# A change to a kernel

A Trainium2 kernel in raw Bass. Each change is traced through the code before it is run; then its result is given, and at the end why.

## The inputs

From the reference program:

~~~python
D_MODEL = 1024
BATCH = 1
SEQ = 256
DEPTH = 2
GRID_W = 64
CTX_LEN = 256
N_EVEN = (DEPTH + 1) // 2
N_ODD = DEPTH // 2
MIX_WIDTH = D_MODEL
DA_HEADS = 4
DA_DK = 64
DA_DV = 2 * DA_DK
MLA_HEADS = 4
MLA_NOPE = 128
MLA_ROPE = 64
MLA_V = 128
MLA_Q_LORA = 256
MLA_KV_LORA = 128
EV_IN = 3 * DA_HEADS * 2 * DA_DK + MLA_Q_LORA + MLA_KV_LORA + MLA_ROPE
NA_HEADS = 16
NA_DH = 64
NA_KH = 8
NA_KW = 16
D_FF = -(-8 * D_MODEL // (3 * 256)) * 256
ROPE_THETA = 10000.0
Q_BLOCK = 128
EPS = 1e-6
NEG_INF = -1e30
CHUNK = 64
PE_DIM = 256
M_HEADS = 4
M_DK = 256
M_DV = 256
M_QK = M_HEADS * M_DK
M_V = M_HEADS * M_DV
CONV_K = 4
R_HEADS = 4
R_DK = 256
R_DV = 512
R_QK = R_HEADS * R_DK
R_V = R_HEADS * R_DV
ROPE_BASE = 10000.0
D_FF_2 = 4 * D_MODEL
IN_SIZES = (M_QK, M_QK, M_V, M_V, M_HEADS, M_HEADS, R_QK, R_QK, R_V, R_V, D_MODEL, D_MODEL)
N_IN = M_QK * 2 + M_V * 2 + M_HEADS * 2 + R_QK * 2 + R_V * 2 + D_MODEL * 2
F_GATE_OFFSET = M_QK * 2 + M_V * 2 + M_HEADS
def setup_inputs(seed=0):
    out = dict(first_inputs(seed))
    for name, value in second_inputs(seed + 1).items():
        if name != "x":
            out[name + "_2"] = value
    return out
def setup_inputs(seed=0):
    import zlib
    import numpy as np
    out = dict(_drawn_inputs(seed))
    spreads = {}
    factors = {'da_q_g': 5.784,
     'da_k_g': 5.042,
     'da_lq1': 200.0,
     'da_lk1': 3.212,
     'da_lq2': 3.305,
     'mla_q_a_g': 8.0,
     'mla_kv_a_g': 5.48,
     'mla_q_g': 8.0,
     'mla_k_g': 8.0,
     'mla_kr_g': 8.0,
     'na_q_g': 8.0,
     'na_k_g': 8.0,
     'na_rpb': 5.832,
     'conv_b_2': 8.0,
     'm_norm_g_2': 3.234,
     'r_norm_g_2': 3.182,
     'b_ff2_2': 3.392,
     'norm3_g_2': 21.02,
     'b_ff1_2': 3.148}
    for name, (base, spread) in spreads.items():
        noise = np.random.default_rng([zlib.crc32(name.encode()), seed]).standard_normal(out[name].shape)
        drawn = base * np.exp(spread * noise) if base else spread * noise
        out[name] = __import__('jax').numpy.asarray(drawn.astype(out[name].dtype))
    for name, factor in factors.items():
        out[name] = (out[name] * factor).astype(out[name].dtype)
    return out
~~~

## The kernel

This version passes the check below. Parts that the changes do not touch are left out, as marked.

~~~python
import itertools
from contextlib import ExitStack
import numpy as np
import concourse.bass as bass
from concourse import mybir
ALU = mybir.AluOpType
ACT = mybir.ActivationFunctionType
F32 = mybir.dt.float32
F32R = mybir.dt.float32r
AX_X = mybir.AxisListType.X
P = 128
D = 1024
KD = D // P
SEQ = 256
TX = SEQ // P
GRID_W = 64
DA_H, DA_DK, DA_DV = 4, 64, 128
ML_H, ML_NOPE, ML_ROPE, ML_V = 4, 128, 64, 128
ML_QL, ML_KVL = 256, 128
ML_QK = ML_NOPE + ML_ROPE
NA_H, NA_DH, NA_KH, NA_KW = 16, 64, 8, 16
# ... lines 22 to 29 left out
NC_ = 512
KC = 4
CHUNK = KC * NC_
# ... lines 33 to 38 left out
MOD_SEQ = [(l, j) for l in range(2) for part in MOD_PARTS[l] for j in part]
# ... lines 40 to 42 left out
RING = 4
HI_RING = 3
# ... lines 45 to 53 left out
    at, out = 0, {}
# ... lines 55 to 66 left out
    half = DA_DK // 2
# ... lines 68 to 86 left out
class Event:
    def __init__(self, sem, name, plan):
        self.sem, self.name, self.plan, self.count = sem, name, plan, 0
    def now(self, *step, by=1):
        self.count += by
        self.plan[(self.name, step)] = self.count
        return self.sem, by
    def after(self, *step):
        return self.sem, self.plan.get((self.name, step), 1)
# ... lines 96 to 102 stand in the diff
    phases = {}
    da, mla, na = [], [], []
    for h in range(DA_H):
        for t in range(4):
            k0, nk = (0, 512) if t < TX else (256, 256)
            da.append(dict(scores=[[(v["dqT"][64 * i:64 * i + 64, h, t * P:(t + 1) * P],
                                     v["dkT"][64 * i:64 * i + 64, h, k0:k0 + nk])] for i in range(2)],
                           nk=nk, dv=DA_DV,
                           value=[v["zv"][:, (k0 // P) + j, h * 128:(h + 1) * 128] for j in range(nk // P)],
# ... lines 112 to 132 left out
def build_program(nc, plan, ins, out):
    x_d, ctx_d, chunks_d, cols_d, rows_d, tabs_d, modb_d, rel_d, brows_d, bgate_d, wgate_d, nrows_d, pT_d = ins
    ctx = ExitStack()
    with ctx:
# ... lines 137 to 154 left out
        wlo_, _ = place("w_lo", RING * CHUNK, F32R, raw_at)
        whi_, _ = place("w_hi", HI_RING * CHUNK, F32R)
        xhi_, xhi_at = place("x_hi", 4096, F32R)
        xlo_, xlo_at = place("x_lo", 4096, F32R)
        free_a, _ = place("free_a", 4096, F32, xhi_at)
        free_b, _ = place("free_b", 4096, F32, xlo_at)
        X_ = place("X", 4 * D)[0]
        X = X_[:, :].rearrange("p (w k t) -> p w k t", w=2, k=KD)
        xn_, xn_at = place("xn", 4 * D)
        xnr_, _ = place("xn_r", 4 * D, F32R, xn_at)
        G, g_at = place("G", 4096)
        G_r, _ = place("G_r", 4096, F32R, g_at)
        SCR, scr_at = place("SCR", 2048)
        SCR_r, _ = place("SCR_r", 2048, F32R, scr_at)
# ... lines 169 to 175 left out
        pT = place("pT", 512)[0]
# ... lines 177 to 180 left out
        stat = place("stat", 216)[0]
        small = place("small", 64)[0]
# ... lines 183 to 185 left out
        BIGR, _ = place("BIGR", n_big, F32R, big_at)
# ... lines 187 to 189 left out
        PS = ctx.enter_context(nc.psum_tensor("PS", [P, 8, 512], F32))
        def col(name):
            return colt[:, cs[name][0]:cs[name][1]]
        def row(name):
            return rowt[:, rs[name][0]:rs[name][1]]
        def tab(name, parts=P):
            return tabt[0:parts, ts[name][0]:ts[name][1]]
        ident = tab("ident")
        def pair_of(t, n, k):
            return tuple(a[:, 0:k * n].rearrange("p (k t) -> p k t", k=k) for a in t)
        hT = {4: pair_of((xhi_, xlo_), 512, KD), 2: pair_of((xhi_, xlo_), 256, KD)}
# ... lines 201 to 206 left out
        xn = xn_[:, :].rearrange("p (t d) -> p t d", t=4)
        big = lambda a, n: BIG[:, a:a + n]
        bigr = lambda a, n: BIGR[:, a:a + n]
        zq, zk, zv = (big(2048 * i, 2048).rearrange("p (t c) -> p t c", t=4) for i in range(3))
        zc = big(6144, 4 * EV_C).rearrange("p (t c) -> p t c", t=4)
# ... lines 212 to 220 stand in the diff
        v["krT"] = big(7936, 512)
# ... lines 222 to 232 stand in the diff
        v["nv"] = big(6144, 4096).rearrange("p (t c) -> p t c", t=4)
        v["nqT"] = pair_of((bigr(10240, 2048), SCR_r), 256, 8)
# ... lines 235 to 239 left out
        units = attention_units(v)
# ... lines 241 to 245 left out
        mv = free_a[:, 2048:4096].rearrange("p (t c) -> p t c", t=2)
# ... lines 247 to 269 left out
        stored = ev("stored")
        stored_s = ev("stored_s")
        squared = ev("squared")
        acted = ev("acted")
        turned = ev("turned")
        copied_v, copied_s = ev("copied_v"), ev("copied_s")
        x_ready, sums_ready, root_ready, normed = ev("x_ready"), ev("sums_ready"), ev("root_ready"), ev("normed")
# ... lines 277 to 283 left out
        pre_turn = ev("pre_turn")
        scored, max_ready, exp_ready, probs_ready = ev("scored"), ev("max_ready"), ev("exp_ready"), ev("probs_ready")
        probs_turned, probsT_ready, attended, y_out = ev("probs_turned"), ev("probsT_ready"), ev("attended"), ev("y_out")
        y_ready = ev("y_ready")
# ... lines 288 to 296 left out
        def copy_plan():
            plan_ = {}
            def add(key, nb, tiles, dst, width=P, kind="plain"):
# ... lines 300 to 313 stand in the diff
                add(("ym", l), 8, 2, parts(ymT), kind="parts")
                add(("yr", l), 16, 2, parts(yrT), kind="parts")
                add(("mg", l), 8, 2, parts(hT_b), kind="parts")
            return plan_
        copies = copy_plan()
# ... lines 319 to 327 stand in the diff
            return col(key[0])[:, key[1] * 8 + k:key[1] * 8 + k + 1]
        def hT_of(key):
# ... lines 330 to 338 left out
        def _(pe):
# ... lines 340 to 370 left out
            def tokens(pair):
                return lambda kt, t: tuple(a[:, kt, t * P:(t + 1) * P] for a in pair)
# ... lines 373 to 447 left out
            def updated(st, l):
                return lambda j, i: x_ready.after(st, l, j, i)
# ... lines 450 to 474 left out
                def between(kg):
                    if left and left.pop(0):
                        sum_of_squares(key, 2, True)
# ... lines 478 to 480 left out
                def between(kg):
                    hook = hooks.get(next(count))
                    if hook:
                        hook()
                return between
            def turn(key, nb, tiles, src, ready=None, b0=0):
                kind = copies[key][4]
                for b in range(b0, b0 + nb):
                    bank = turn_bank(key, b)
                    claim(bank)
                    for t in range(tiles):
                        if ready and b == b0:
                            pe.wait_ge(*ready(t))
                        mm = pe.transpose(PS[:, bank, t * P:(t + 1) * P], src(b, t), ident)
# ... lines 495 to 500 stand in the diff
                for b in range(nb):
                    bank = turn_bank(key, b)
# ... lines 503 to 509 left out
            def await_copies(key, nb):
                pe.wait_ge(*copied_v.after(key, (nb - 1) // 2 * 2))
                if nb > 1:
# ... lines 513 to 523 stand in the diff
                    for i, mats in enumerate(d["scores"]):
                        for m, (a, b) in enumerate(mats):
                            mm = pe.matmul(PS[:, s + i, 0:d["nk"]], a, b, start=m == 0, stop=m == len(mats) - 1)
# ... lines 527 to 562 stand in the diff
                def scores(u):
                    s = pair_banks(u)[0]
                    claim(s, s + 1)
                    for x, y in ((0, 0), (0, 1), (1, 0)):
                        for i, (a, b) in enumerate(us[u]["scores"]):
                            mm = pe.matmul(PS[:, s + i, :], a[x], b[y], start=x == y, stop=x == 1, skip_group_check=True)
                    mm.then_inc(*scored.now("na", u))
                    reader[s] = reader[s + 1] = exp_ready.after("na", u)
                def turn_probs(u, i):
                    b = pair_banks(u)[1][i]
                    pe.wait_ge(*probs_ready.after("na", u, i))
                    claim(b)
                    for j in range(4):
                        keys = slice(j * P, (j + 1) * P)
                        mm = pe.transpose(PS[:, b, keys], probs["na"][:, u % 2, i, keys], ident)
                    mm.then_inc(*probs_turned.now("na", u, i))
                    reader[b] = probsT_ready.after("na", u, i)
# ... lines 580 to 639 left out
            def mod_end(l, part):
                mod_turn()
                reader[4] = mod_stored.after(l, part)
# ... lines 643 to 646 left out
            def lora(st, first, k_tiles, width):
                c, w = take_chunk(st, 0, 1)
                for t in range(4):
# ... lines 650 to 656 left out
                    ends(mm, c, st, 0, t)
# ... lines 658 to 697 stand in the diff
                tiles_of = ("ffn", l)
                first_u = 1 if l else 2
                n0 = 0
                for part, n in enumerate(FF_PARTS[l]):
                    project_feat("ffn_in", l, n, hT[tiles], n0=n0, tiles_of=tiles_of, between=between, width=width,
                                 freed=lambda j, i: (unit_acted if i < first_u else stored).after("ffn_in", l, j, i))
# ... lines 704 to 716 left out
            for _ in range(4):
# ... lines 718 to 726 stand in the diff
            root_of_squares(("mix", 1), 4)
            project_tok("od_q", 1, 2, KD, tokens(hT[4]), 1, tiles_of=("mix", 1))
            project_tok("od_kv", 1, 4, KD, tokens(hT[4]), 2)
            pe.wait_ge(*pre_turn.after("na"))
# ... lines 731 to 931 left out
        def _(act):
            def link(ins, e=act_chain, *key):
                ins.then_inc(*e.now(*key))
                act.wait_ge(e.sem, e.count)
# ... lines 936 to 938 left out
            def split_to(last):
                while state["split"] < min(last + 1, len(chunks)):
                    i = state["split"]
                    n = chunks[i]
                    state["split"] += 1
                    act.wait_ge(*w_in[n % RING].after(n))
                    if i >= HI_RING:
                        act.wait_ge(*projected.after("used", chunks[i - HI_RING]))
                    act.activation(w_hi[:, i % HI_RING, :], ring[:, n % RING, :], ACT.Copy).then_inc(*hi_ready.now(n))
# ... lines 948 to 953 left out
            def copy_turned(key, b0=0, nb=None):
# ... lines 955 to 962 stand in the diff
                        act.wait_ge(*turned.after(key, b))
                        act.activation(dst(b)[0], src, ACT.Copy).then_inc(*copied_s.now(key, b))
            def square(key, tiles, k):
                acc, _, sq = sums[tiles]
# ... lines 967 to 969 left out
                act.activation(dst.rearrange("p (w t) -> p w t", t=256), X[:, 0:tiles // 2, k, :],
                               ACT.Square).then_inc(*x_squared.now(key, k))
# ... lines 972 to 1014 left out
            def root(key, n, d):
# ... lines 1016 to 1046 stand in the diff
                def exps(u):
                    s = pair_banks(u)[0]
                    for i in range(2):
                        act.wait_ge(*max_ready.after("na", u, i))
                        if u >= 2:
                            act.wait_ge(*probs_turned.after("na", u - 2, i))
                        k = 2 * (u % 4) + i
                        act.activation(probs["na"][:, u % 2, i, :], PS[:, s + i, :], ACT.Exp,
                                       bias=stat[:, 192 + k:193 + k],
                                       accum_out=stat[:, 200 + k:201 + k]).then_inc(*exp_ready.now("na", u, i))
                    exp_ready.alias("na", u)
                def copy_probs(u):
                    for i, b in enumerate(pair_banks(u)[1]):
                        act.wait_ge(*probs_turned.after("na", u, i))
                        act.activation(probT[:, u % 2, i, :], PS[:, b, :], ACT.Copy).then_inc(*probsT_ready.now("na", u, i))
# ... lines 1062 to 1067 left out
            def modulation(n):
                act.wait_ge(*projected.after("mod", n))
                if n >= 4:
                    act.wait_ge(*mod_turned.after(n - 4))
                act.activation(mod_rows_of(n), PS[:, 5 + n % MOD_BANKS, :], ACT.Copy).then_inc(*mod_rows.now(n))
# ... lines 1073 to 1108 left out
            root("ckv", 4, 128)
            split_to(first_ev + 3)
# ... lines 1111 to 1158 stand in the diff
                square(("ffn", 0), 4, k)
                if k == 3:
# ... lines 1161 to 1314 left out
        def _(dve):
            def link(ins, e=vec_chain, *key):
                ins.then_inc(*e.now(*key))
                dve.wait_ge(e.sem, e.count)
# ... lines 1319 to 1321 left out
            def lo_to(last):
                while made[0] < min(last + 1, len(chunks)):
                    i = made[0]
                    made[0] += 1
                    c = chunks[i]
                    dve.wait_ge(*hi_ready.after(c))
                    dve.tensor_tensor(w_lo[:, c % RING, :], ring[:, c % RING, :], w_hi[:, i % HI_RING, :].bitcast(F32),
                                      ALU.subtract).then_inc(*lo_ready.now(c))
# ... lines 1330 to 1420 left out
            def group_rms(key, x4, sq, gains, by_act=False):
                rms_sums(key, x4, sq, by_act)
                rms_scale(key, x4, gains)
            def rope(x5, t, tmp):
# ... lines 1425 to 1434 left out
                dve.tensor_tensor(x1, a, b, ALU.subtract)
# ... lines 1436 to 1454 stand in the diff
                    link(dve.scalar_tensor_tensor(r, stat[:, o:o + 1], neg_lam, r, ALU.mult, ALU.mult))
# ... lines 1456 to 1479 stand in the diff
                    s = pair_banks(u)[0]
                    if u == len(us) // 2:
                        dve.wait_ge(*rel_in[1].after())
                    dve.wait_ge(*scored.after("na", u))
                    for i in range(2):
                        near = PS[:, s + i, 0:256]
                        link(dve.tensor_tensor(near, near, us[u]["bias"][:, i, :], ALU.add))
# ... lines 1487 to 1489 left out
                def norms(u):
                    for i in range(2):
                        o, r = 200 + 2 * (u % 4) + i, 208 + 2 * (u % 4) + i
                        dve.wait_ge(*exp_ready.after("na", u, i))
                        link(dve.reciprocal(stat[:, r:r + 1], stat[:, o:o + 1]))
                        p = probs["na"][:, u % 2, i, :]
                        dve.tensor_scalar(p, p, stat[:, r:r + 1], None, ALU.mult).then_inc(*probs_ready.now("na", u, i))
                def outs(u):
                    pair, q = us[u]["out"]
                    dve.wait_ge(*attended.after("na", u))
                    split([a[:, pair, q] for a in yT_na], PS[:, pair_banks(u)[2], 0:P]).then_inc(*y_out.now("na", u))
# ... lines 1501 to 1625 left out
            def ev_store(j):
                store("ev_in", 0, 1, 2, lambda j, g: ev_out[j][:, 2 * g:2 * g + 2, :], j)
# ... lines 1628 to 1633 stand in the diff
            group_rms("cq", zc[:, :, 0:256].unsqueeze(2), ev_scratch, [(0, 1, row("mla_q_a_g"))])
# ... lines 1635 to 1642 left out
            def da_rms(key, z, gain):
                by_head = z.rearrange("p t (g d) -> p t g d", d=64)
                for g in range(2):
# ... lines 1646 to 1652 stand in the diff
            ev_store(1)
# ... lines 1654 to 1696 stand in the diff
            swiglu(0, 4, ("mix", 1))
            norm_mod(("mix", 1), 4, 2, None, lambda k: lo_for("ffn_out", 0, 5) if k == 3 else None)
            store("od_q", 1, 2, 1, lambda j, g: nq[:, :, j * 512:(j + 1) * 512])
            dve.wait_ge(stored.sem, stored.count)
# ... lines 1701 to 1703 left out
            dve.wait_ge(stored.sem, stored.count)
# ... lines 1705 to 2002 left out
def weight_chunks(w):
    k, n = w.shape
    kg, nb = -(-k // (KC * P)), -(-n // NC_)
    full = np.zeros((kg * KC * P, nb * NC_), w.dtype)
    full[:k, :n] = w
    return full.reshape(kg, KC, P, nb, NC_).transpose(3, 0, 2, 1, 4).reshape(nb * kg, P, CHUNK)
# ... lines 2009 to 2020 left out
def lay_out(i):
    chunks = []
    mod_w = [weight_chunks(i["mod_w"][l]) for l in range(2)]
    mods = [mod_w[l][2 * j + kg][None] for l, j in MOD_SEQ for kg in range(2)]
    def mod_next(n):
        chunks.extend(mods[:n])
        del mods[:n]
    def among(weights, every):
        for n, w in enumerate(weights):
            chunks.append(w[None])
            if n % every == every - 1:
                mod_next(every)
    for l in range(2):
# ... lines 2034 to 2043 stand in the diff
        n0 = 0
        for n in FF_PARTS[l]:
# ... lines 2046 to 2063 left out
        for half in (slice(0, 2048), slice(2048, 4096)):
# ... lines 2065 to 2095 left out
    for _ in range(2):
        nc = bacc.Bacc("TRN2", target_bir_lowering=False, num_devices=1, dynamic_dma_scratch_size=2048)
        ins = [nc.dram_tensor(n + "_in", a.shape, F32, kind="ExternalInput").ap() for n, a in zip(NAMES, arrays)]
# ... lines 2099 to 2102 left out
~~~

## The check

Each version is built for the chip and then run in the instruction-level simulator with its race detector on. The run must end, and the outputs must be finite and agree with the reference within bounds. A version can fail by a data race, a semaphore race, a deadlock, NaN or inf, wrong values, a read of memory that it has not written, or a refusal by the build. The simulator fills memory that was never written with NaN and refuses most reads of bytes that still belong to an earlier tile. The race detector takes semaphore waits and drains, with what follows from them, as order. Queue order serves between TensorE's matmuls and transposes, except in the row-tile case below; on another engine it does not order a compute instruction's write after an earlier compute instruction's read, whatever the distance. It also counts as data races, when nothing orders them, two engines on one PSUM bank and 32-partition quadrant, reads included; two matmuls from different row tiles of one tiling mode into one bank and quadrant; and two Pool instructions in which different Q7 cores both read or both write the same 16 partitions, the cores being counted from each operand's start partition. A wait on an engine's compute instruction covers its earlier compute instructions. Most reads of SBUF or PSUM bytes last written under another tensor's name are refused, padding included.

## Change 1, to the kernel above

~~~diff
--- before.py
+++ after.py
@@ -96,7 +96,21 @@
     def alias(self, *step):
         self.plan[(self.name, step)] = self.count
 def attention_banks(ph, u):
-    return (2 + 2 * (u % 3), 0, 1, u % 3) if ph == "da" else (4 + u % 4, u % 2, 2 + u % 2, u % 4)
+    return (2 * (u % 2), 6, 7, u % 3) if ph == "da" else (4 + u % 2, 6, 7, u % 4)
+def attention_steps():
+    steps = [("da", 0), ("da", 1)]
+    d = 2
+    for m in range(4 * ML_H):
+        for _ in range(2 if m < 3 else 1):
+            if d < 4 * DA_H:
+                steps.append(("da", d))
+                d += 1
+        steps.append(("mla", m))
+    return steps
+def stat_cols(ph, u):
+    if ph == "mla":
+        return 176 + u % 4, 180 + u % 4, 184 + u % 4
+    return 192 + 2 * (u % 4), 200 + 2 * (u % 4), 212 + u % 4
 def pair_banks(u):
     return 4 + 2 * (u % 2), (0, 1), 2 + u % 2
 def attention_units(v):
@@ -212,9 +226,11 @@
         ev_out = [zc, zq, zk, zv]
         q_l0 = big(8448, 3072).rearrange("p (t c) -> p t c", t=4)
         k_l0, mv_l0 = (G[:, 2048 * i:2048 * i + 2048].rearrange("p (t h d) -> p t h d", t=4, h=4) for i in range(2))
-        v = {"zv": zv, "y4": xn, "mv": mv_l0}
-        v["dqT"] = free_b[:, 0:2048].rearrange("p (h t) -> p h t", h=4)
-        v["dkT"] = free_b[:, 2048:4096].rearrange("p (h t) -> p h t", h=4)
+        y4 = free_b[:, :].rearrange("p (t d) -> p t d", t=4)
+        y4T = pair_of((xhi_, xnr_), 512, KD)
+        v = {"zv": zv, "y4": y4, "mv": mv_l0}
+        v["dqT"] = xn_[:, 0:2048].rearrange("p (h t) -> p h t", h=4)
+        v["dkT"] = xn_[:, 2048:4096].rearrange("p (h t) -> p h t", h=4)
         v["qnT"] = big(0, 2048).rearrange("p (h t) -> p h t", h=4)
         v["knT"] = big(2048, 2048).rearrange("p (h t) -> p h t", h=4)
         v["qrT"] = big(6144, 1024).rearrange("p (h t) -> p h t", h=2)
@@ -222,11 +238,12 @@
         cT = pair_of((xnr_[:, 0:1536], xnr_[:, 1536:3072]), 512, 3)
         ev_scratch = xn_[:, 3072:4096]
         mod_row_bufs = [SCR[:, :], big(8192, 2048)]
+        uq_squares = [big(4096, 1536), SCR[:, 0:1536]]
         probs = {"da": free_a[:, 0:3072].rearrange("p (b i k) -> p b i k", b=3, i=2),
-                 "mla": free_a[:, 0:2048].rearrange("p (b i k) -> p b i k", b=4, i=1),
+                 "mla": G[:, 0:2048].rearrange("p (b i k) -> p b i k", b=4, i=1),
                  "na": big(0, 2048).rearrange("p (b i k) -> p b i k", b=2, i=2)}
         mix4 = free_a[:, 3072:4096].rearrange("p (b k) -> p b k", b=2)
-        probsT = {"da": SCR[:, 0:1024], "mla": free_a[:, 3072:4096], "na": X_[:, 2048:4096]}
+        probsT = {"da": SCR[:, 0:1024], "mla": SCR[:, 1024:2048], "na": X_[:, 2048:4096]}
         squares = free_b
         nq = big(0, 2048).rearrange("p (t c) -> p t c", t=2)
         nk_ = big(2048, 4096).rearrange("p (t c) -> p t c", t=4)
@@ -300,14 +317,14 @@
                 plan_[key] = (nb, tiles, width, dst, kind)
             def parts(pair):
                 return lambda b: (pair[0][:, b, :], pair[1][:, b, :])
-            add("daq", 4, 4, lambda b: v["dqT"][:, b, :])
-            add("dak", 4, 4, lambda b: v["dkT"][:, b, :])
+            add("daq", 4, 4, lambda b: v["dqT"][:, b, :], kind="one")
+            add("dak", 4, 4, lambda b: v["dkT"][:, b, :], kind="one")
             add("mlac", 3, 4, parts(cT), kind="parts")
             add("mlakr", 1, 4, lambda b: v["krT"])
             add("qn", 4, 4, lambda b: v["qnT"][:, b, :])
             add("qr", 2, 4, lambda b: v["qrT"][:, b, :])
             add("kn", 4, 4, lambda b: v["knT"][:, b, :])
-            add("y0", 8, 4, parts(hT[4]), kind="parts")
+            add("y0", 8, 4, parts(y4T), kind="parts")
             add("naq", 8, 2, parts(v["nqT"]), kind="parts")
             add("nak", 8, 4, parts(v["nkT"]), kind="parts")
             for l in range(2):
@@ -319,9 +336,14 @@
         def turn_bank(key, b):
             if key in ("mlac", "mlakr"):
                 return (4, 5, 7)[b]
+            if key in ("daq", "dak"):
+                return 6 + b % 2
+            if key == "y0":
+                return b % 4
             return (4, 5, 0, 1)[b % 4] if key[0] == "ym" else 4 + b % 4
         def mod_rows_of(n):
-            return mod_row_bufs[0 if n < 3 else 1][:, (n % 4) * 512:(n % 4) * 512 + 512]
+            at = (0, 512, 1536)[n] if n < 3 else (n % 4) * 512
+            return mod_row_bufs[0 if n < 3 else 1][:, at:at + 512]
         def gain_of(key, k):
             if key == "out":
                 return col("fin_g")[:, k:k + 1]
@@ -495,6 +517,8 @@
                     mm.then_inc(*turned.now(key, b))
                     if kind == "plain":
                         reader[bank] = (copied_s if b % 2 else copied_v).after(key, b)
+                    elif kind == "one":
+                        reader[bank] = copied_s.after(key, b)
                     else:
                         reader[bank] = copied_v.after(key, b)
             def turn_halves(key, nb, src):
@@ -513,11 +537,10 @@
                     pe.wait_ge(*copied_s.after(key, nb // 2 * 2 - 1))
             def copied(key, n=KD):
                 return lambda kg: copied_v.after(key, min(KC * kg + KC, n) - 1)
-            def attend(ph):
-                us = units[ph]
-                probT = probsT[ph].rearrange("p (b k) -> p b k", b=2)
-                def scores(u):
-                    d = us[u]
+            def attend(at_start, at_step):
+                probT = {ph: probsT[ph].rearrange("p (b k) -> p b k", b=2) for ph in ("da", "mla")}
+                def scores(ph, u):
+                    d = units[ph][u]
                     s = attention_banks(ph, u)[0]
                     n = len(d["scores"])
                     claim(*range(s, s + n))
@@ -527,36 +550,39 @@
                     mm.then_inc(*scored.now(ph, u))
                     for i in range(n):
                         reader[s + i] = exp_ready.after(ph, u)
-                def turn_probs(u):
+                def turn_probs(ph, u):
                     _, b, _, slot = attention_banks(ph, u)
                     pe.wait_ge(*(exp_ready if ph == "mla" else probs_ready).after(ph, u))
                     claim(b)
-                    for j in range(us[u]["nk"] // P):
+                    for j in range(units[ph][u]["nk"] // P):
                         keys = slice(j * P, (j + 1) * P)
                         prob = mix4[:, u % 2, :] if ph == "da" else probs[ph][:, slot, 0, :]
                         mm = pe.transpose(PS[:, b, keys], prob[:, keys], ident)
                     mm.then_inc(*probs_turned.now(ph, u))
                     reader[b] = probsT_ready.after(ph, u)
-                def values(u):
-                    d = us[u]
+                def values(ph, u):
+                    d = units[ph][u]
                     b = attention_banks(ph, u)[2]
                     pe.wait_ge(*probsT_ready.after(ph, u))
                     claim(b)
                     n = d["nk"] // P
                     for j in range(n):
-                        pT_, val = probT[:, u % 2, j * P:(j + 1) * P], d["value"][j]
+                        pT_, val = probT[ph][:, u % 2, j * P:(j + 1) * P], d["value"][j]
                         mm = pe.matmul(PS[:, b, 0:P], pT_, val, start=j == 0, stop=j == n - 1)
                     mm.then_inc(*attended.now(ph, u))
                     reader[b] = y_out.after(ph, u)
-                scores(0)
-                scores(1)
-                for u in range(len(us)):
-                    if u + 2 < len(us):
-                        scores(u + 2)
-                    if u >= 1:
-                        values(u - 1)
-                    turn_probs(u)
-                values(len(us) - 1)
+                steps = attention_steps()
+                scores(*steps[0])
+                scores(*steps[1])
+                at_start()
+                for i, step in enumerate(steps):
+                    if i + 2 < len(steps):
+                        scores(*steps[i + 2])
+                    if i >= 1:
+                        values(*steps[i - 1])
+                    turn_probs(*step)
+                    at_step(i)
+                values(*steps[-1])
             def attend_pairs():
                 us = units["na"]
                 probT = probsT["na"].rearrange("p (b i k) -> p b i k", b=2, i=2)
@@ -658,40 +684,57 @@
                     reader[2 * pair] = reader[2 * pair + 1] = stored_s.after(st, 0, t, 0)
                 used(c)
             def even_mixer():
-                def ev_in(j, tiles_of=None, between=lambda kg: mod_chunk()):
-                    project_tok("ev_in", 0, 1, KD, tokens(hT[4]), 2, n0=j, tiles_of=tiles_of, between=between,
+                def ev_in(j, mods, tiles_of=None):
+                    project_tok("ev_in", 0, 1, KD, tokens(hT[4]), 2, n0=j, tiles_of=tiles_of, between=mods,
                                 width=NC_ if j else EV_C)
-                ev_in(0, ("mix", 0))
-                ev_in(1)
+                def mods(first, second):
+                    def between(kg):
+                        for _ in range((first, second)[kg]):
+                            mod_chunk()
+                    return between
+                ev_in(0, mods(1, 2), ("mix", 0))
+                ev_in(1, mods(2, 2))
                 pe.wait_ge(*pre_turn.after("mla_c"))
                 turn("mlac", 3, 4, lambda b, t: zc[:, t, b * P:(b + 1) * P])
                 turn_halves("mlakr", 1, lambda b, t, half: zc[:, t, 384:448])
-                ev_in(2)
+                ev_in(2, mods(1, 2))
                 pe.wait_ge(*copied_v.after("mlac", 2))
                 pe.wait_ge(*copied_s.after("mlac", 2))
                 lora("uq", 0, 2, 384)
                 mod_chunk()
                 lora("ukv", 2, 1, 512)
                 mod_chunk()
-                ev_in(3)
-                mod_chunk()
-                mod_chunk()
-                mod_end(0, 1)
-                pe.wait_ge(*pre_turn.after("da"))
+                pe.wait_ge(*pre_turn.after("daq"))
                 turn("daq", 4, 4, lambda b, t: zq[:, t, b * P:(b + 1) * P])
-                turn("dak", 4, 4, lambda b, t: zk[:, t, b * P:(b + 1) * P])
-                await_copies("daq", 4)
-                await_copies("dak", 4)
-                attend("da")
-                pe.wait_ge(*pre_turn.after("mla_q"))
-                heads = q_l0.rearrange("p t (h d) -> p t h d", h=4)
-                turn("qn", 4, 4, lambda b, t: heads[:, t, b, 0:128])
-                turn_halves("qr", 2, lambda b, t, half: heads[:, t, 2 * b + half, 128:192])
-                turn("kn", 4, 4, lambda b, t: k_l0[:, t, b, :])
-                await_copies("mlakr", 1)
-                for k in ("qn", "qr", "kn"):
-                    await_copies(k, copies[k][0])
-                attend("mla")
+                def turn_dak(kg):
+                    if kg == 0:
+                        mod_end(0, 1)
+                        pe.wait_ge(*pre_turn.after("dak"))
+                        turn("dak", 4, 4, lambda b, t: zk[:, t, b * P:(b + 1) * P])
+                ev_in(3, turn_dak)
+                pe.wait_ge(*copied_s.after("daq", 3))
+                pe.wait_ge(*copied_s.after("dak", 3))
+                def turn_latent():
+                    pe.wait_ge(*pre_turn.after("mla_q"))
+                    heads = q_l0.rearrange("p t (h d) -> p t h d", h=4)
+                    turn("qn", 4, 4, lambda b, t: heads[:, t, b, 0:128])
+                    turn_halves("qr", 2, lambda b, t, half: heads[:, t, 2 * b + half, 128:192])
+                    pe.wait_ge(*pre_turn.after("mla_k"))
+                    turn("kn", 4, 4, lambda b, t: k_l0[:, t, b, :])
+                    await_copies("mlakr", 1)
+                    for k in ("qn", "qr", "kn"):
+                        await_copies(k, copies[k][0])
+                def turn_y(b0, nb):
+                    if b0 == 0:
+                        pe.wait_ge(*y_ready.after("ev", 0))
+                    for b in range(b0, b0 + nb):
+                        turn("y0", 1, 4, lambda b, t: y4[:, t, b * P:(b + 1) * P], b0=b,
+                             ready=lambda t: y_out.after("mla", 4 * (b - 4) + 3) if b >= 4 else y_ready.after("ev", 0))
+                def at_step(i):
+                    if i in (29, 30, 31):
+                        turn_y(2 * (i - 29), 2)
+                attend(turn_latent, at_step)
+                turn_y(6, 2)
             def swiglu(l, tiles):
                 width = tiles * P
                 between = None if l else mod_row
@@ -718,9 +761,7 @@
                 mod_chunk()
             mod_end(0, 0)
             even_mixer()
-            pe.wait_ge(*y_ready.after("ev", 0))
-            turn("y0", KD, 4, lambda b, t: xn[:, t, b * P:(b + 1) * P], ready=lambda t: y_out.after("mla", 15))
-            project_feat("w_out", 0, 2, hT[4], width=512, freed=updated("w_out", 0), need=copied("y0"), between=mod_row)
+            project_feat("w_out", 0, 2, y4T, width=512, freed=updated("w_out", 0), need=copied("y0"), between=mod_row)
             mod_end(0, 2)
             root_of_squares(("ffn", 0), 4)
             swiglu(0, 4)
@@ -955,8 +996,8 @@
                 blocks, tiles, width, dst, kind = copies[key]
                 for b in range(b0, b0 + (nb or blocks)):
                     src = PS[:, turn_bank(key, b), 0:tiles * P]
-                    if kind == "plain":
-                        if b % 2:
+                    if kind in ("plain", "one"):
+                        if b % 2 or kind == "one":
                             act.wait_ge(*turned.after(key, b))
                             act.activation(dst(b), src, ACT.Copy).then_inc(*copied_s.now(key, b))
                     elif kind == "parts":
@@ -1016,31 +1057,32 @@
                 act.wait_ge(*sums_ready.after(key))
                 link(act.activation(stat[:, 64:64 + n], stat[:, 0:n], ACT.Sqrt, bias=eps, scale=1.0 / d),
                      root_ready, key)
-            def attend(ph, at_unit=None):
-                us = units[ph]
-                probT = probsT[ph].rearrange("p (b k) -> p b k", b=2)
-                def exps(u):
-                    d = us[u]
+            def attend(at_start, at_step):
+                probT = {ph: probsT[ph].rearrange("p (b k) -> p b k", b=2) for ph in ("da", "mla")}
+                def exps(ph, u):
+                    d = units[ph][u]
                     s, _, _, slot = attention_banks(ph, u)
+                    top, total, _ = stat_cols(ph, u)
                     act.wait_ge(*max_ready.after(ph, u))
                     for i in range(len(d["scores"])):
-                        k = 2 * (u % 4) + i
                         ins = act.activation(probs[ph][:, slot, i, 0:d["nk"]], PS[:, s + i, 0:d["nk"]], ACT.Exp,
-                                             bias=stat[:, 192 + k:193 + k],
-                                             accum_out=stat[:, 200 + k:201 + k])
+                                             bias=stat[:, top + i:top + i + 1],
+                                             accum_out=stat[:, total + i:total + i + 1])
                     ins.then_inc(*exp_ready.now(ph, u))
-                def copy_probs(u):
+                def copy_probs(ph, u):
+                    nk = units[ph][u]["nk"]
                     act.wait_ge(*probs_turned.after(ph, u))
-                    act.activation(probT[:, u % 2, 0:us[u]["nk"]], PS[:, attention_banks(ph, u)[1], 0:us[u]["nk"]],
+                    act.activation(probT[ph][:, u % 2, 0:nk], PS[:, attention_banks(ph, u)[1], 0:nk],
                                    ACT.Copy).then_inc(*probsT_ready.now(ph, u))
-                exps(0)
-                exps(1)
-                for u in range(len(us)):
-                    copy_probs(u)
-                    if u + 2 < len(us):
-                        exps(u + 2)
-                    if at_unit:
-                        at_unit(u)
+                steps = attention_steps()
+                exps(*steps[0])
+                exps(*steps[1])
+                at_start()
+                for i, step in enumerate(steps):
+                    copy_probs(*step)
+                    if i + 2 < len(steps):
+                        exps(*steps[i + 2])
+                    at_step(i)
             def attend_pairs():
                 us = units["na"]
                 probT = probsT["na"].rearrange("p (b i k) -> p b i k", b=2, i=2)
@@ -1111,48 +1153,63 @@
             root("kr", 4, 64)
             split_to(first_ev + 4)
             copy_turned("mlac")
+            def square_part(key, j, z, g):
+                act.wait_ge(*stored.after("ev_in", 0, j, g))
+                act.activation(ev_scratch, z[:, 2 * g:2 * g + 2, :].rearrange("p t c -> p (t c)"),
+                               ACT.Square).then_inc(*squared.now((key, g)))
+            square_part("daq", 1, zq, 0)
             root(("daq", 0), 16, 64)
             split_to(first_ev + 5)
+            square_part("daq", 1, zq, 1)
             root(("daq", 1), 16, 64)
+            modulation(1)
             split_to(first_ev + 6)
+            square_part("dak", 2, zk, 0)
             root(("dak", 0), 16, 64)
             for t in range(4):
-                if t == 2:
-                    split_to(first_ev + 7)
-                    root(("dak", 1), 16, 64)
                 act.wait_ge(*projected.after("uq", 0, t, 0))
                 act.activation(q_l0[:, t, :].rearrange("p (s n) -> p s n", s=2), PS[:, 2 * (t % 2):2 * (t % 2) + 2, 0:384],
                                ACT.Copy).then_inc(*stored_s.now("uq", 0, t, 0))
-            split_to(first_ev + 8)
+                if t == 1:
+                    split_to(first_ev + 7)
+            act.wait_ge(*stored_s.after("uq", 0, 3, 0))
+            for part in range(2):
+                act.activation(uq_squares[part], q_l0[:, 2 * part:2 * part + 2].rearrange("p t c -> p (t c)"),
+                               ACT.Square).then_inc(*squared.now("mlaq", part))
+            square_part("dak", 2, zk, 1)
             for t in range(4):
                 act.wait_ge(*projected.after("ukv", 0, t, 0))
                 pair = PS[:, 2 * (t % 2):2 * (t % 2) + 2, :].rearrange("p s (h a d) -> p s h a d", h=2, a=2)
                 for a, dst in ((0, k_l0), (1, mv_l0)):
                     ins = act.activation(dst[:, t].rearrange("p (s h) d -> p s h d", s=2), pair[:, :, :, a, :], ACT.Copy)
                 ins.then_inc(*stored_s.now("ukv", 0, t, 0))
-            modulation(1)
-            act.wait_ge(*stored_s.after("ukv", 0, 3, 0))
-            act.activation(xn_[:, 0:3072], q_l0.rearrange("p t c -> p (t c)"), ACT.Square).then_inc(*squared.now("mlaq"))
+                if t == 0:
+                    root(("dak", 1), 16, 64)
+            split_to(first_ev + 8)
+            modulation(2)
+            copy_turned("daq")
             split_to(first_ev + 9)
             root("mlaq", 16, 192)
-            act.activation(xn_[:, 0:2048], k_l0.rearrange("p t h d -> p (t h d)"), ACT.Square).then_inc(*squared.now("mlak"))
+            act.wait_ge(*stored_s.after("ukv", 0, 3, 0))
+            act.activation(big(4096, 2048), k_l0.rearrange("p t h d -> p (t h d)"), ACT.Square).then_inc(*squared.now("mlak"))
+            copy_turned("dak")
             root("mlak", 16, 128)
-            modulation(2)
-            split_to(first_ev + 11)
             act.wait_ge(*lam_logit.after())
             act.activation(small[:, 20:22], small[:, 18:20], ACT.Exp).then_inc(*lam_exp.now())
-            copy_turned("daq")
-            copy_turned("dak")
-            attend("da")
-            copy_turned("qn")
-            copy_turned("qr")
-            copy_turned("kn")
-            def dao_root(u):
-                if u in range(2, 14, 3):
-                    root(("dao", u // 3), 4, 128)
-            attend("mla", dao_root)
+            def copy_latent():
+                copy_turned("qn")
+                copy_turned("qr")
+                copy_turned("kn")
+            def at_step(i):
+                if i in (4, 8):
+                    split_to(first_ev + 9 + i // 4)
+                if i in (11, 27):
+                    root(("dao", i // 16), 8, 128)
+                if i in (29, 30, 31):
+                    copy_turned("y0", 2 * (i - 29), 2)
+            attend(copy_latent, at_step)
             first = place_of[plan["first chunk", "w_out", 0]]
-            copy_turned("y0")
+            copy_turned("y0", 6, 2)
             split_to(first + 2)
             for k in range(KD):
                 act.wait_ge(*x_ready.after("w_out", 0, k // 4, k % 4))
@@ -1436,19 +1493,19 @@
                 link(dve.tensor_tensor(x2, c, d, ALU.add))
             def halves(x3):
                 return x3.rearrange("p g (r h j) -> p g r h j", r=2, h=2)
-            def attend(ph, at_unit=None):
-                us = units[ph]
-                def maxes(u):
-                    d, s = us[u], attention_banks(ph, u)[0]
+            def attend(at_start, at_step):
+                def maxes(ph, u):
+                    d, s = units[ph][u], attention_banks(ph, u)[0]
                     n = len(d["scores"])
                     dve.wait_ge(*scored.after(ph, u))
-                    o = 192 + 2 * (u % 4)
-                    dve.tensor_reduce(stat[:, o:o + n], PS[:, s:s + n, 0:d["nk"]], AX_X, ALU.max,
+                    top = stat_cols(ph, u)[0]
+                    dve.tensor_reduce(stat[:, top:top + n], PS[:, s:s + n, 0:d["nk"]], AX_X, ALU.max,
                                       negate=True).then_inc(*max_ready.now(ph, u))
-                def norms(u):
+                def norms(ph, u):
                     if ph == "mla":
                         return
-                    o, r, nk = 200 + 2 * (u % 4), stat[:, 212 + u % 4:213 + u % 4], us[u]["nk"]
+                    _, o, r = stat_cols(ph, u)
+                    r, nk = stat[:, r:r + 1], units[ph][u]["nk"]
                     slot = attention_banks(ph, u)[3]
                     dve.wait_ge(*exp_ready.after(ph, u))
                     link(dve.reciprocal(r, stat[:, o + 1:o + 2]))
@@ -1456,24 +1513,26 @@
                     dve.scalar_tensor_tensor(mix4[:, u % 2, 0:nk], probs[ph][:, slot, 1, 0:nk], r,
                                              probs[ph][:, slot, 0, 0:nk], ALU.mult, ALU.add
                                              ).then_inc(*probs_ready.now(ph, u))
-                def outs(u):
-                    d, b = us[u], attention_banks(ph, u)[2]
-                    o, r = 200 + 2 * (u % 4), stat[:, 212 + u % 4:213 + u % 4]
+                def outs(ph, u):
+                    d, b = units[ph][u], attention_banks(ph, u)[2]
+                    _, o, r = stat_cols(ph, u)
+                    r = stat[:, r:r + 1]
                     dve.wait_ge(*exp_ready.after(ph, u))
                     link(dve.reciprocal(r, stat[:, o:o + 1]))
                     dve.wait_ge(*attended.after(ph, u))
                     dve.tensor_scalar(d["out"], PS[:, b, 0:d["dv"]], r, None, ALU.mult).then_inc(*y_out.now(ph, u))
-                maxes(0)
-                maxes(1)
-                for u in range(len(us)):
-                    norms(u)
-                    if u + 2 < len(us):
-                        maxes(u + 2)
-                    if u >= 1:
-                        outs(u - 1)
-                    if at_unit:
-                        at_unit(u)
-                outs(len(us) - 1)
+                steps = attention_steps()
+                maxes(*steps[0])
+                maxes(*steps[1])
+                at_start()
+                for i, step in enumerate(steps):
+                    norms(*step)
+                    if i + 2 < len(steps):
+                        maxes(*steps[i + 2])
+                    if i >= 1:
+                        outs(*steps[i - 1])
+                    at_step(i)
+                outs(*steps[-1])
             def attend_pairs():
                 us = units["na"]
                 def maxes(u):
@@ -1628,6 +1687,7 @@
             for name, factor in (("da_out_g", 1.0 - LAM_INIT), ("da_q_g", DA_DK ** -0.5), ("mla_q_g", ML_QK ** -0.5),
                                  ("na_q_g", NA_DH ** -0.5)):
                 link(dve.tensor_scalar(row(name), row(name), factor, None, ALU.mult))
+            link(dve.tensor_tensor(row("mla_q_g")[:, 0:128], row("mla_q_g")[:, 0:128], row("mla_k_g"), ALU.mult))
             lo_to(ev + 2)
             ev_store(0)
             dve.wait_ge(stored.sem, stored.count)
@@ -1646,7 +1706,7 @@
                     if g:
                         lo_to(ev + (7 if key == "dak" else 5))
                     part = by_head[:, 2 * g:2 * g + 2]
-                    rms_sums((key, g), part, ev_scratch)
+                    rms_sums((key, g), part, ev_scratch, by_act=True)
                     rms_scale((key, g), part, [(0, 8, gain)])
                 for t in range(TX):
                     rope(halves(by_head[:, t]), t, ev_scratch)
@@ -1654,43 +1714,58 @@
             copy_turned("mlac")
             copy_turned("mlakr")
             da_rms("daq", zq, row("da_q_g"))
+            link(dve.memset(small[:, 16:17], 0.0), pre_turn, "daq")
             lo_to(ev + 6)
             ev_store(2)
-            dve.wait_ge(stored.sem, stored.count)
             da_rms("dak", zk, row("da_k_g"))
-            link(dve.memset(small[:, 16:17], 0.0), pre_turn, "da")
+            link(dve.memset(small[:, 16:17], 0.0), pre_turn, "dak")
             qh = q_l0.rearrange("p t (g d) -> p t g d", g=4)
             lo_to(ev + 8)
-            rms_sums("mlaq", qh, xn_, by_act=True)
+            for part in range(2):
+                dve.wait_ge(*squared.after("mlaq", part))
+                ins = dve.tensor_reduce(stat[:, 8 * part:8 * part + 8], uq_squares[part].rearrange("p (n d) -> p n d", d=192),
+                                        AX_X, ALU.add)
+            link(ins, sums_ready, "mlaq")
             lo_to(ev + 9)
             rms_scale("mlaq", qh, [(0, 4, row("mla_q_g"))])
             for t in range(TX):
-                rope(halves(qh[:, t, :, 128:192]), t, ev_scratch)
-            group_rms("mlak", k_l0, xn_, [(0, 4, row("mla_k_g"))], by_act=True)
+                rope(halves(qh[:, t, :, 128:192]), t, pT)
             link(dve.memset(small[:, 16:17], 0.0), pre_turn, "mla_q")
-            ev_store(3)
-            lo_to(ev + 11)
-            modulation(0, 1)
+            group_rms("mlak", k_l0, big(4096, 2048), [], by_act=True)
+            link(dve.memset(small[:, 16:17], 0.0), pre_turn, "mla_k")
             dve.wait_ge(*lam_exp.after())
             link(dve.tensor_tensor(small[:, 22:23], small[:, 21:22], small[:, 20:21], ALU.subtract))
             link(dve.tensor_scalar(neg_lam, small[:, 22:23], -LAM_INIT, None, ALU.add))
-            copy_turned("daq")
-            copy_turned("dak")
-            attend("da")
-            for k in ("qn", "qr", "kn"):
-                copy_turned(k)
-            yd = xn[:, :, 0:512].rearrange("p t (g d) -> p t g d", g=4)
-            def dao(u):
-                h = u // 3
-                if u in range(1, 13, 3):
-                    rms_sums(("dao", h), yd[:, :, h:h + 1], free_b)
-                if u in range(3, 15, 3):
-                    h -= 1
-                    rms_scale(("dao", h), yd[:, :, h:h + 1], [(0, 1, row("da_out_g"))])
-                    if h == 3:
-                        link(dve.memset(small[:, 16:17], 0.0), y_ready, "ev", 0)
-            attend("mla", dao)
-            copy_turned("y0")
+            modulation(0, 1)
+            ev_store(3)
+            yd = y4[:, :, 0:512].rearrange("p t (g d) -> p t g d", g=4)
+            def copy_latent():
+                for k in ("qn", "qr", "kn"):
+                    copy_turned(k)
+            def dao_sums(h):
+                sq = pT[:, :].rearrange("p (t d) -> p t d", t=4)
+                link(dve.tensor_tensor(sq, yd[:, :, h], yd[:, :, h], ALU.mult))
+                link(dve.tensor_reduce(stat[:, 4 * (h % 2):4 * (h % 2) + 4], sq, AX_X, ALU.add), sums_ready, ("dao", h // 2))
+            def dao_scale(part):
+                dve.wait_ge(*root_ready.after(("dao", part)))
+                link(dve.reciprocal(stat[:, 128:136], stat[:, 64:72]))
+                for h in range(2):
+                    for t in range(4):
+                        o, r = yd[:, t, 2 * part + h, :], stat[:, 128 + 4 * h + t:129 + 4 * h + t]
+                        ins = dve.scalar_tensor_tensor(o, o, r, row("da_out_g"), ALU.mult, ALU.mult)
+                link(ins, y_ready, "ev", 0) if part else link(ins)
+            def at_step(i):
+                if i in (4, 10, 18, 26):
+                    dve.wait_ge(*y_out.after(*attention_steps()[i - 1]))
+                    dao_sums((4, 10, 18, 26).index(i))
+                if i in (12, 28):
+                    dao_scale(i // 16)
+                if i in (6, 9):
+                    lo_to(ev + 8 + i // 3)
+                if i in (29, 30, 31):
+                    copy_turned("y0", 2 * (i - 29), 2)
+            attend(copy_latent, at_step)
+            copy_turned("y0", 6, 2)
             steps = {(0, 0): 12, (1, 0): 13, (1, 1): 14}
             residual("w_out", 0, 2, 0, ("ffn", 0), lambda j, i: lo_to(ev + steps.get((j, i), 0)))
             norm_mod(("ffn", 0), 4, 2, (0, 2), lambda k: lo_to(ev + 15) if k == 5 else None)
@@ -2034,10 +2109,11 @@
         if l == 0:
             mod_next(8)
             ev_w = i["ev_w_in"][0]
-            among(np.concatenate([weight_chunks(ev_w[:, 1536:]), weight_chunks(ev_w[:, 0:1024])]), 1)
+            for n, w in enumerate(np.concatenate([weight_chunks(ev_w[:, 1536:]), weight_chunks(ev_w[:, 0:1024])])):
+                chunks.append(w[None])
+                mod_next((1, 2, 2, 2, 1, 2)[n])
             among(np.concatenate([flat_chunk(i["mla_w_uq"][0]), flat_chunk(i["mla_w_ukv"][0])]), 1)
-            among(weight_chunks(ev_w[:, 1024:1536]), 1)
-            mod_next(2)
+            chunks.append(weight_chunks(ev_w[:, 1024:1536]))
         else:
             chunks.append(weight_chunks(i["od_w_in"][0]))
         among(weight_chunks(i["w_out"][l]), 2)
~~~

### Trace

1. Hunks in order.
- `attention_banks`: da scores in pairs 0-1 and 2-3, mla scores in 4/5, turned probabilities in 6, values in 7. `attention_steps` and `stat_cols` are new.
- y4 moves to free_b, dqT/dkT to xn, y4T to x_hi + xn_r. mla probs move to G[0:2048], its probsT to SCR[1024:2048]. `uq_squares` is big 4096:5632 and SCR 0:1536.
- daq/dak become kind "one". Turn banks are 6+b%2 for daq/dak and b%4 for y0. Mod rows sit at 0, 512, 1536.
- PE, ACT and DVE `attend` are merged, each with `at_start`/`at_step`.
- `even_mixer` gets new mod counts, dak turned inside `ev_in(3)`, and the latent turns inside attention.
- ACT gets the squares, splits and roots in a new order.
- DVE folds `mla_k_g` into `mla_q_g`, uses pT as scratch and reorders its stages.
- `lay_out` gets new chunk counts.

2. Steps by hand. 0-3 are da0-3, 4 mla0, 5-6 da4-5, 7 mla1, 8-9 da6-7, 10 mla2, 11 da8, 12 mla3, then alternating: 17 da11, 25 da15, 26 mla10, 27-31 mla11-15. That is 32 steps. `dao_sums` runs at 4, 10, 18, 26 behind `y_out` of steps 3, 9, 17, 25, which are da3, da7, da11, da15: the last unit of each head. The counts agree.

3. Chunk order. The layout gives ev0, 1 mod, ev1, 2, ev2, 2, ev3, 2, ev4, 1, ev5, 2, uq, 1, ukv, 1, ev8, ev9. PE consumes mods (1,2), (2,2), (1,2), then one after each lora. Both sums are 12, in the same order.

4. Can the rings block? Count from ev0 = 0: ev5 is 13, uq 16, ukv 18, ev8 20, ev9 21. uq reuses the slot of mod 12, freed after ev4. ukv reuses 14, freed in ev_in(2). ev9 reuses 17, the mod after uq. `w_hi` for ev chunk 9 needs `used` of chunk 6, which is uq. w_out's first two need ukv and ev8, both consumed before attention. ACT's `split_to(first_ev + 7)` after uq t=1 needs PE at uq, which needs lo 6; DVE makes that before `ev_store(2)`. No cycle.

5. dak inside `ev_in(3)`. PE waits `pre_turn.after("dak")` at kg 0. DVE needs `root(("dak", 1), 16, 64)`, issued by ACT after ukv t=0, which PE has already produced. `mod_end(0, 1)` needs row 2; ACT runs `modulation(2)` ahead of `copy_turned("daq")`. The dak turns in banks 6/7 claim daq's `copied_s`. DVE reaches `modulation(0, 1)` and `ev_store(3)` after `lam_exp`, which ACT gives after copying dak. This closes, provided the open ev_in accumulation is outside 4, 6 and 7; its bank lines are left out.

6. Squares in ev_scratch. Could ACT overwrite a part DVE is still reducing or using in rope? daq part 1 follows `root(("daq", 0)...)`, which waits for the sums. dak part 0 waits `stored.after("ev_in", 0, 2, 0)`, issued by DVE after daq's rope. dak part 1 follows root dak 0. Keys agree: `squared.now((key, g))` against the key passed to `rms_sums`. The removed `dve.wait_ge(stored.sem, stored.count)` is replaced by the chain stored, ACT square, squared. `big(4096, 2048)` for k squares follows root mlaq, so uq part 0 has been reduced, and zv is stored only later.

7. SCR. Row 1 at 512:1024 lies under `uq_squares[1]`, SCR 0:1536. Is it turned first? If n packs eight chunks, row 1 ends at the first mod of ev_in(2), and three mods on PE precede uq. The square waits for uq t=3, which covers earlier PE work. Whether `mod_chunk` turns row 1 there is left out. Row 2 at 1536 is clear of the squares and is turned in `mod_end(0, 1)`, before any probsT write.

8. dqT/dkT over cT and ev_scratch. daq turns follow both loras on PE; dak follows `pre_turn` after rope. ACT copies wait `turned`. The later mla rope uses pT, so it leaves dkT alone. These bytes are written and read as xn.

9. Attention, middle trip i=9. PE issues scores for step 11 (da8, banks 0-1; da6 was their last tenant, exp claimed), values(8), turn_probs(9). Bank 6 claims `probsT_ready` of step 8; bank 7 claims `y_out`. For mix4, does DVE norms(u) precede PE's read of u-2? For consecutive da steps, DVE's `outs` of step i-2 waited `attended` at iteration i-1, before norms(i), and that covers the turn. SCR slots: `probs_turned(i)` comes after values(i-1) on PE. da probs slot u%3 and mla slot u%4 are protected by scored and max.

10. G: mla exps overwrite k_l0. Scores of mla0 are issued after `turn_latent`, so kn is already read. qnT/knT over zq/zk follow the daq/dak turns; qrT over zc follows the mlac turn.

11. y4 in free_b over x_lo: the first `outs` follows `ev_store(3)`, so ev_in(3)'s reads are done. The da exps into free_a follow max_ready, also behind that store.

12. Tail. ACT root dao 1 at i=27 waits DVE 26; DVE 28 scales and gives y_ready; PE 29 turns y blocks 0,1 into banks 0,1; ACT and DVE copy at 29. Blocks 4,5 at i=31 need mla3 and mla7; blocks 6,7 need mla11 and mla15. da15 was turned at step 25, so x_hi (probs, mix4) and xn (dqT) are dead when written. No cycle. stat 0:8 is rewritten at steps 18 and 26, after DVE waited root dao 0 at 12; 128:136 and 176:188 are disjoint.

13. The k gain. q·(k∘g) equals (q∘g)·k on the 128 nope columns; the fold touches `[:, 0:128]` only, and rope acts on 128:192. `rms_scale` with `[]` must still apply the reciprocal; its body is left out. The new product runs early in one linked chain.

14. pT as scratch. Rope of four 64-wide heads needs four temporaries of 128, exactly 512; dao squares need 4·128 = 512. It fits. But pT also holds an input, `pT_d`. Is it loaded late, or already consumed? The load and reader lines are left out, so the question stays open as the main risk.

15. Weighing. Every printed ordering closes. Unproved are pT's load time, row 1's turn and `[]` gains. The riskiest new access that printed lines settle is ACT's write of dkT over ev_scratch, closed by `pe.wait_ge(*pre_turn.after("dak"))`. A pass is forecast; if it fails, wrong values through pT are the likeliest form.

Verdict before the run: it passes the check (chance of passing: 68 in 100).

### Result

The version passed the check.

## Why change 1 passed

A near version read memory that it had not written, or went out of bounds:

~~~text
RuntimeError: Attempt to read data for sbuf tensor x_lo_53 (id: 11) accessed memory that's potentially conflicting with
  - free_b_55 (line 167, 
~~~

From that version to this one (the hunks that bear on the fault; 4 others are left out):

~~~diff
--- before.py
+++ after.py
@@ -227,7 +227,9 @@
         q_l0 = big(8448, 3072).rearrange("p (t c) -> p t c", t=4)
         k_l0, mv_l0 = (G[:, 2048 * i:2048 * i + 2048].rearrange("p (t h d) -> p t h d", t=4, h=4) for i in range(2))
-        v = {"zv": zv, "y4": xn, "mv": mv_l0}
-        v["dqT"] = free_b[:, 0:2048].rearrange("p (h t) -> p h t", h=4)
-        v["dkT"] = free_b[:, 2048:4096].rearrange("p (h t) -> p h t", h=4)
+        y4 = free_b[:, :].rearrange("p (t d) -> p t d", t=4)
+        y4T = pair_of((xhi_, xnr_), 512, KD)
+        v = {"zv": zv, "y4": y4, "mv": mv_l0}
+        v["dqT"] = xn_[:, 0:2048].rearrange("p (h t) -> p h t", h=4)
+        v["dkT"] = xn_[:, 2048:4096].rearrange("p (h t) -> p h t", h=4)
         v["qnT"] = big(0, 2048).rearrange("p (h t) -> p h t", h=4)
         v["knT"] = big(2048, 2048).rearrange("p (h t) -> p h t", h=4)
@@ -1187,8 +1189,8 @@
             modulation(2)
             copy_turned("daq")
-            act.wait_ge(*stored_s.after("ukv", 0, 3, 0))
-            act.activation(xn_[:, 0:2048], k_l0.rearrange("p t h d -> p (t h d)"), ACT.Square).then_inc(*squared.now("mlak"))
             split_to(first_ev + 9)
             root("mlaq", 16, 192)
+            act.wait_ge(*stored_s.after("ukv", 0, 3, 0))
+            act.activation(big(4096, 2048), k_l0.rearrange("p t h d -> p (t h d)"), ACT.Square).then_inc(*squared.now("mlak"))
             copy_turned("dak")
             root("mlak", 16, 128)
@@ -1728,7 +1730,7 @@
             rms_scale("mlaq", qh, [(0, 4, row("mla_q_g"))])
             for t in range(TX):
-                rope(halves(qh[:, t, :, 128:192]), t, ev_scratch)
+                rope(halves(qh[:, t, :, 128:192]), t, pT)
             link(dve.memset(small[:, 16:17], 0.0), pre_turn, "mla_q")
-            group_rms("mlak", k_l0, xn_, [], by_act=True)
+            group_rms("mlak", k_l0, big(4096, 2048), [], by_act=True)
             link(dve.memset(small[:, 16:17], 0.0), pre_turn, "mla_k")
             dve.wait_ge(*lam_exp.after())
~~~

The tightest place is the early turn of `daq`. PE now turns it before `ev_in(3, turn_dak)`, and ACT copies it out, while `ev_in(3)` still has to read its inputs through `tokens(hT[4])`, which are `x_hi` and `x_lo`. `free_b` is placed at `xlo_at`, the bytes of `x_lo`.

The near version kept `v["dqT"]` and `v["dkT"]` in `free_b`. Its message is a read of `x_lo_53` that meets `free_b_55`. The likely pair is ACT's `copy_turned("daq")` and a matmul of `ev_in(3)`; the message names the tensors, not the instructions. The rule comes from the check's text and the message: most reads of bytes last written under another tensor's name are refused. The activations would be lost anyway.

Here `v["dqT"] = xn_[:, 0:2048]...` keeps `x_lo` intact. `y4` takes `free_b`, but the first `outs` comes after DVE's `ev_store(3)`, which needs the finished projection. In the kernel before the change, `ev_in(3)` preceded `turn("daq", ...)`.

The move forces two scratch uses to move as well. The squares of `k_l0` leave `xn_[:, 0:2048]`, now dqT, for `big(4096, 2048)`. The latent rope leaves `ev_scratch`, now part of dkT, for `pT`, since no printed wait holds ACT's dak copy until that rope is done; of DVE's mlaq work it waits only for the sums, through root mlaq. Either omission alone was not run.

On a chip. No chip run of this version is shown, and a pass in the simulator leaves that open.

The trace in hindsight. The forecast was right. Steps 8 and 11 decided it: step 8 places dqT/dkT in `xn` behind the loras and `pre_turn`, and step 11 finds `free_b` first written by `outs` after `ev_store(3)`. The trace never says that dqT in `x_lo` would break `ev_in(3)`, and step 15 names the `ev_scratch` overlap as the riskiest access that printed lines settle. The 32 steps, the 12 mods and the ring positions up to 21 recount correctly. Steps 5, 7, 13 and 14 leaned on left-out lines, and step 7's eight chunks per row was a guess. The pass settles, for the simulator, the doubts on pT's load, row 1's turn and the `[]` gains.

To carry over. When a turn or copy is moved ahead of a projection, check whether its destination is an alias of the operand that the projection still reads, and recheck every scratch use of the buffer that becomes the new destination.
